# A change to a kernel

A Trainium2 kernel in Tile. Each change is traced through the code before it is run; then its result is given, and at the end why.

## The inputs

From the reference program:

~~~python
D_MODEL = 1024
BATCH = 1
SEQ = 512
DEPTH = 2
HEAD_DIM = 64
MLA_HEADS = 8
MLA_Q_RANK = 256
MLA_KV_RANK = 128
MLA_NOPE = 64
MLA_ROPE = 32
MLA_V = 64
DSA_HEADS = 4
IDX_HEADS = 8
IDX_DIM = 32
DSA_TOPK_MAX = 256
DIL_CONFIGS = ((128, 1), (512, 4), (2048, 16))
DIL_HEADS = 4
MIX_WIDTH = (MLA_HEADS + DSA_HEADS + DIL_HEADS) * HEAD_DIM
ROPE_THETA = 500000.0
ROT_HEAD_DIMS = HEAD_DIM // 4
ROT_IDX_DIMS = IDX_DIM // 4
Q_BLOCK = 128
N_GROUPS = 4
EXPERTS_PER_GROUP = 8
TOP_K_IN_GROUP = 2
EXPERT_HIDDEN = 256
DEEPNORM_ALPHA = (2.0 * DEPTH) ** 0.25
DEEPNORM_BETA = (8.0 * DEPTH) ** -0.25
LN_EPS = 1e-5
RMS_EPS = 1e-6
NEG_INF = -1e30
IN_SPLITS = (MLA_Q_RANK, MLA_KV_RANK, MLA_ROPE,
             DSA_HEADS * HEAD_DIM, HEAD_DIM, HEAD_DIM,
             IDX_HEADS * IDX_DIM, IDX_DIM, IDX_HEADS,
             3 * len(DIL_CONFIGS) * DIL_HEADS * HEAD_DIM)
IN_COLS = sum(IN_SPLITS)
kernel_name = "hybrid_mla_dsa_dilated_hmoe_deepnorm"
def setup_inputs(seed: int = 0) -> dict:
    key = jax.random.key(seed)
    ks = jax.random.split(key, 20)
    def nrm(k, shape, scale):
        return jax.random.normal(k, shape, jnp.float32) * scale
    x = nrm(ks[0], (BATCH, SEQ, D_MODEL), 1.0)
    positions = (jax.random.randint(ks[1], (BATCH, 1), 0, 4096, dtype=jnp.int32)
                 + jnp.arange(SEQ, dtype=jnp.int32)[None, :])
    G, E, F = N_GROUPS, EXPERTS_PER_GROUP, EXPERT_HIDDEN
    return {
        "x": x,
        "positions": positions,
        "w_in": nrm(ks[2], (DEPTH, D_MODEL, IN_COLS), D_MODEL ** -0.5),
        "mla_q_norm": 1.0 + nrm(ks[3], (DEPTH, MLA_Q_RANK), 0.02),
        "mla_kv_norm": 1.0 + nrm(ks[4], (DEPTH, MLA_KV_RANK), 0.02),
        "mla_w_uq": nrm(ks[5], (DEPTH, MLA_Q_RANK, MLA_HEADS * (MLA_NOPE + MLA_ROPE)), MLA_Q_RANK ** -0.5),
        "mla_w_ukv": nrm(ks[6], (DEPTH, MLA_KV_RANK, MLA_HEADS * (MLA_NOPE + MLA_V)), MLA_KV_RANK ** -0.5),
        "w_o": nrm(ks[7], (DEPTH, MIX_WIDTH, D_MODEL), MIX_WIDTH ** -0.5 * DEEPNORM_BETA),
        "ln1_g": 1.0 + nrm(ks[8], (DEPTH, D_MODEL), 0.02),
        "ln1_b": nrm(ks[9], (DEPTH, D_MODEL), 0.02),
        "router_group_w": nrm(ks[10], (DEPTH, D_MODEL, G), D_MODEL ** -0.5),
        "router_group_b": nrm(ks[11], (DEPTH, G), 0.01),
        "router_expert_w": nrm(ks[12], (DEPTH, G, D_MODEL, E), D_MODEL ** -0.5),
        "router_expert_b": nrm(ks[13], (DEPTH, G, E), 0.01),
        "expert_w_gate": nrm(ks[14], (DEPTH, G, E, D_MODEL, F), D_MODEL ** -0.5),
        "expert_w_up": nrm(ks[15], (DEPTH, G, E, D_MODEL, F), D_MODEL ** -0.5),
        "expert_w_down": nrm(ks[16], (DEPTH, G, E, F, D_MODEL), F ** -0.5 * DEEPNORM_BETA),
        "ln2_g": 1.0 + nrm(ks[17], (DEPTH, D_MODEL), 0.02),
        "ln2_b": nrm(ks[18], (DEPTH, D_MODEL), 0.02),
    }
def setup_inputs(seed=0):
    import zlib
    import numpy as np
    out = dict(_drawn_inputs(seed))
    spreads = {}
    factors = {'mla_q_norm': 8.0, 'mla_kv_norm': 8.0, 'router_group_b': 7.206, 'router_expert_b': 7.43}
    for name, (base, spread) in spreads.items():
        noise = np.random.default_rng([zlib.crc32(name.encode()), seed]).standard_normal(out[name].shape)
        drawn = base * np.exp(spread * noise) if base else spread * noise
        out[name] = __import__('jax').numpy.asarray(drawn.astype(out[name].dtype))
    for name, factor in factors.items():
        out[name] = (out[name] * factor).astype(out[name].dtype)
    return out
~~~

## The kernel

This version passes the check below. Parts that the changes do not touch are left out, as marked.

~~~python
import numpy as np
from contextlib import ExitStack
import concourse.bass as bass
import concourse.tile as tile
from concourse import mybir
F32 = mybir.dt.float32
F32R = mybir.dt.float32r
BF = mybir.dt.bfloat16
I32 = mybir.dt.int32
AF = mybir.ActivationFunctionType
OP = mybir.AluOpType
AX = mybir.AxisListType
D, S, DEPTH = 1024, 512, 2
NT = S // 128
NK = D // 128
# ... lines 16 to 21 left out
NE, FH, CAP = 32, 256, 64
MAX_ITEMS = 16
UNIT = 3072
# ... lines 25 to 53 left out
def trunk(tc, a, out, dbg=None):
    nc = tc.nc
    V, A, G, PE, SP = nc.vector, nc.scalar, nc.gpsimd, nc.tensor, nc.sync
    dbg = dbg or {}
    es = ExitStack()
    with es:
        cp = es.enter_context(tc.tile_pool(name="cp", bufs=1))
        small = es.enter_context(tc.tile_pool(name="small", bufs=2))
        slots = es.enter_context(tc.tile_pool(name="slots", bufs=4))
        raws = es.enter_context(tc.tile_pool(name="raws", bufs=1))
# ... lines 64 to 66 left out
        dr = es.enter_context(tc.tile_pool(name="dr", bufs=2, space=bass.MemoryType.DRAM))
        def bank(tag):
            return ps.tile([128, 512], F32, name=tag, tag=tag)
        turn = {}
        def copy(o, i, key="c", pattern="AV", scale=None):
            n = turn.get(key, 0)
            turn[key] = n + 1
            e = pattern[n % len(pattern)]
            if e == "A":
                A.activation(o, i, AF.Copy, scale=1.0 if scale is None else scale)
            elif scale is None:
                (V if e == "V" else G).tensor_copy(o, i)
            else:
                (V if e == "V" else G).tensor_scalar(o, i, scale, None, op0=OP.mult)
        def mm(o, l, r, start, stop):
            return PE.matmul(o, l, r, start=start, stop=stop, skip_group_check=True)
# ... lines 83 to 87 left out
        def cc(name):
            return cst[:, CO[name][0] - KEPT:CO[name][1] - KEPT]
        ident = cc("ident")
# ... lines 91 to 144 left out
            RAW[0] = raws.tile([128, UNIT], F32, name="raw", tag="raw")
# ... lines 146 to 175 left out
            (V if e_lo == "V" else G).tensor_tensor(lo, x, hi.bitcast(F32), OP.subtract)
# ... lines 177 to 195 left out
        def norm_rows(j):
            gb = cp.tile([128, 2, D], F32, name="gb", tag="gb")
# ... lines 198 to 201 left out
        for l in range(DEPTH):
# ... lines 203 to 211 left out
            if l == 0:
# ... lines 213 to 215 left out
                for h in range(4):
                    load_quarter(Wc[0, 0], w_in_src(0, 0), h, 328, "G")
                    xr = at.tile([128, 2, S], F32, name="u", tag="u" if h < 3 else "G", bufs=3)
# ... lines 219 to 229 left out
            def project(c, i, dests, tag="acc"):
                n = chunks[c][1]
                acc = bank(tag)
# ... lines 233 to 283 left out
            lv = cp.tile([128, 2, NK, 2], F32, name="lv", tag="lv", bufs=2)
# ... lines 285 to 288 left out
            rw = cp.tile([128, NK, 36], F32, name="rw", tag="rw")
# ... lines 290 to 426 left out
            def unit(kind, name):
                if kind == "X":
                    return xroom[:, 0:UNIT]
                pool, tag, bufs = dict(U=(slots, "U", 4), A=(ums, "Um", 3), R=(raws, "raw", 1), m=(units["m"], "m", 2), T=(units["m"], "T", 2))[kind]
                return pool.tile([128, UNIT], F32, name=name, tag=tag, bufs=bufs)
# ... lines 432 to 445 left out
            y2 = dr.tile([S, D], F32, name="y2", tag="y2")
# ... lines 447 to 476 left out
            m0 = causalb.unsqueeze(1).to_broadcast([128, 2, 128])
            m1 = bfc[:, 1:3].unsqueeze(1).to_broadcast([128, 2, 2, 128])
            m12 = bfc[:, 2:4].unsqueeze(2).to_broadcast([128, 2, 2, 128])
# ... lines 480 to 485 left out
            q2 = at.tile([128, 4, S], F32R, name="q2", tag="G", bufs=3)
            k2 = at.tile([128, 2, S], F32R, name="k2", tag="u", bufs=3)
            G.tensor_copy(k2[:, 0], kB)
            G.tensor_tensor(k2[:, 1], kB, k2[:, 0].bitcast(F32), OP.subtract)
            for f in range(2):
                hi, lo = slice(64 * f, 64 * f + 64), slice(64 - 64 * f, 128 - 64 * f)
                A.activation(q2[hi, f::2], qB[hi], AF.Copy)
                G.tensor_tensor(q2[lo, f::2], qB[hi], q2[hi, f::2].bitcast(F32), OP.subtract)
            while pend:
                pend.pop(0)()
            for i in range(NT):
                for f in range(2):
                    dil_unit(i, [(1, f), (1, f + 2), (2, f), (2, f + 2)], m12, (128 * i, 128))
                for g in (1, 2):
                    V.tensor_reduce(out=stC[:, g, i, 1], in_=dp[:, 3584 + 2048 * (g - 1) + 512 * i:4096 + 2048 * (g - 1) + 512 * i].rearrange("p (h k) -> p h k", h=4), op=OP.add, axis=AX.X)
            d1 = dr.tile([S, 2, 8], F32, name="d1", tag="d1")
            for g in (1, 2):
                SP.dma_start(d1[:, g - 1].rearrange("(p r) c -> p r c", r=NT), stC[:, g].rearrange("p r a h -> p r (a h)"))
            stN = small.tile([128, NT, 2, 8], F32, name="stN", tag="stN", bufs=1)
            SP.dma_start(stN, d1.rearrange("(t p) g c -> p t g c", p=128))
            wt = small.tile([128, 5, NT, 4], F32, name="wt", tag="wt", bufs=1)
            wp = small.tile([128, NT, 2, 4], F32, name="wp", tag="wp", bufs=1)
            def dil_weights():
# ... lines 509 to 512 left out
                for g in range(3):
                    V.tensor_tensor(wt[:, g], wt[:, 3], negs[g], OP.subtract)
                A.activation(wt[:, 0:3], wt[:, 0:3], AF.Exp)
# ... lines 516 to 520 left out
                wb = small.tile([128, NT, 2, 4], F32, name="wb", tag="wb", bufs=1)
# ... lines 522 to 525 left out
                SP.dma_start(d2.rearrange("(t p) g c -> p t g c", p=128), wb)
                SP.dma_start(wp, d2.rearrange("(p r) g c -> p r g c", r=NT))
# ... lines 528 to 540 left out
            def attention(heads, product, v, units, finish):
                os_ = {}
                for i in range(NT):
# ... lines 544 to 546 left out
                    for hs in us:
                        def scores(i=i, n=n, hs=hs, PT=PT):
                            nh = len(hs)
                            s = bank("S" if turn_no() % 2 else "acc")
                            for j, h in enumerate(hs):
                                product(i, h, s[:, n * j:n * j + n])
                            sv = s[:, :n * nh].rearrange("p (h k) -> p h k", h=nh)
                            st = small.tile([128, 3, 2], F32, name="st4", tag="st4", bufs=6)
                            V.tensor_reduce(out=st[:, 0, :nh], in_=sv, op=OP.max, axis=AX.X, negate=True)
                            pt = ring("P")
                            for j, h in enumerate(hs):
                                A.activation(pt[:, n * j:n * j + n], s[:, n * j:n * j + n], AF.Exp, bias=st[:, 0, j:j + 1],
                                             accum_out=st[:, 1, j:j + 1])
                            V.reciprocal(st[:, 2, :nh], st[:, 1, :nh])
                            for j, h in enumerate(hs):
# ... lines 562 to 564 left out
                        def turn_(i=i, n=n, hs=hs, PT=PT):
                            pt = PT[hs]
                            for j, h in enumerate(hs):
                                PT[h] = ring("PT")
                                transposes(PT[h][:, :n], [pt[:, n * j + 128 * b:n * j + 128 * b + 128] for b in range(i + 1)],
                                           128, None, "A")
                        def values(i=i, PT=PT):
                            if not os_:
                                for p in range(heads // 2):
                                    os_[p] = bank("o")
                            for j in range(i + 1):
                                for h in range(heads):
                                    r = 64 * (h % 2)
                                    mm(os_[h // 2][r:r + 64, 128 * i:128 * i + 128], v(h, j), PT[h][:, 128 * j:128 * j + 128],
# ... lines 579 to 583 left out
            def dsa_product(i, h, s):
                n, q = 128 * (i + 1), q2[:, h, 128 * i:128 * i + 128]
                mm(s, q, k2[:, 0, :n], True, False)
                mm(s, q, k2[:, 1, :n], False, False)
                mm(s, identb, sel[i] if i else causalb, False, True)
            oB = at.tile([128, 2, S], F32, name="oB", tag="u", bufs=3)
            attention(4, dsa_product, lambda h, j: vB[:, j, :],
                      lambda i: [(0, 2), (1, 3)] if i < 2 else [(h,) for h in range(4)],
                      lambda o, p: A.activation(oB[:, p], o, AF.Copy))
            stages.insert(5, (dil_weights, nothing, nothing))
            oC = at.tile([128, 2, S], F32, name="oC", tag="u", bufs=3)
            for p in range(2):
                ob = {}
                for i in range(NT):
# ... lines 598 to 610 left out
                    def values(p=p, i=i, PT=PT, nb=nb, ob=ob):
                        if not ob:
                            ob[0], ob[1] = bank("o"), bank("o")
                        for b in range(nb):
                            for h in (2 * p, 2 * p + 1):
                                r = 64 * (h % 2)
                                mm(ob[0][r:r + 64, 128 * i:128 * i + 128], vC[:, 0, i - nb + 1 + b, 64 * h:64 * h + 64],
                                   PT[h][:, 128 * b:128 * b + 128], b == 0, b == nb - 1)
                        for g in (1, 2):
                            for h in (2 * p, 2 * p + 1):
                                r = 64 * (h % 2)
                                mm(ob[1][r:r + 64, 128 * i:128 * i + 128], vC[:, g, i, 64 * h:64 * h + 64],
                                   PT[h][:, 128 * (nb + g - 1):128 * (nb + g)], g == 1, g == 2)
                        if i == NT - 1:
                            A.activation(oC[:, p], ob[0], AF.Copy)
# ... lines 626 to 631 left out
            def outputs():
                OH[0] = xhp.tile([128, 2, NK, S], F32R, name="oh", tag="xh")
# ... lines 634 to 638 left out
            def latent_v():
                wuv = ring("PT")
                SP.dma_start(wuv, a["w_uv"][l])
                for i in range(NT):
                    t = bank("acc")
                    mm(t, cT[:, 2, 128 * i:128 * i + 128], wuv, True, True)
                    copy(vA[:, i], t, "va")
            def latent_rope():
                UB[0] = ums.tile([128, 6, S], F32R, name="ub", tag="Um")
                uqr = UB[1] = at.tile([128, NT, MLA_H, 32], F32, name="uqr", tag="u", bufs=3)
                for i in range(NT):
                    t = bank("acc")
                    for k in range(2):
                        mm(t[:, :256], cT[:, k, 128 * i:128 * i + 128], wqr[0][:, k], k == 0, k == 1)
                    copy(uqr[:, i].rearrange("p h d -> p (h d)"), t[:, :256], "uq")
                for h in (0, 4):
                    rope(at, uqr[:, :, h:h + 4], "m", G)
            def latent_room():
                ks = at.tile([128, 2, 2, S], F32R, name="k", tag="G", bufs=3), UB[0][:, 0:4].rearrange("p (r h) s -> p r h s", r=2)
                for j, k in enumerate(ks):
                    q = at.tile([128, 2, 2, S], F32R, name="q", tag="G", bufs=3)
                    QK[j], QK[j + 2] = (q, k), (q, k)
                    kp = kpe[64:96].unsqueeze(1).to_broadcast([32, 2, S])
                    split(k[64:96, 0], k[64:96, 1], kp, "A", "G")
            def latent_qk(p):
                wq = at.tile([128, 2, 128], F32, name="wq", tag="wq", bufs=2)
                SP.dma_start(wq, a["w_uq"][l, p])
                wk = at.tile([128, 128], F32, name="wk", tag="wk", bufs=2)
                SP.dma_start(wk, a["w_uk"][l, p])
                q, k = QK[p]
                t = bank("acc")
                for j in range(2):
                    mm(t, wq[:, j], cT[:, j], j == 0, j == 1)
                for h in range(2):
                    split(q[0:64, 0, h], q[0:64, 1, h], t[64 * h:64 * h + 64])
                t = bank("acc")
                mm(t, wk, cT[:, 2], True, True)
                for h in range(2):
                    split(k[0:64, 0, h], k[0:64, 1, h], t[64 * h:64 * h + 64])
            def latent_ropeT(p):
                q, t = QK[p][0], bank("T")
                for i in range(NT):
                    PE.transpose(t[:64, 128 * i:128 * i + 128], UB[1][:, i, 2 * p:2 * p + 2].rearrange("p h d -> p (h d)"), ident)
                for h in range(2):
                    split(q[64:96, 0, h], q[64:96, 1, h], t[32 * h:32 * h + 32])
            def latent_product(p):
                def product(i, h, s):
                    c, n = slice(128 * i, 128 * i + 128), 128 * (i + 1)
                    q, k = QK[p]
                    for j, (tq, tk) in enumerate(((0, 0), (0, 1), (1, 0))):
                        mm(s, q[:96, tq, h, c], k[:96, tk, h, :n], j == 0, False)
                    mm(s[:, c], identb, causalb, False, True)
                return product
            UB, wqr = {}, {}
            def load_rope():
                wqr[0] = ring("PT", (2, 256))
                SP.dma_start(wqr[0], a["w_uqr"][l])
# ... lines 696 to 702 left out
            for p in range(MLA_H // 2):
                at0 = len(stages)
                attention(2, latent_product(p), lambda h, j, p=p: vA[:, j, 128 * p + 64 * h:128 * p + 64 * h + 64],
                          lambda i: [(0, 1)] if i < 2 else [(0,), (1,)], lambda o, _, p=p: finish(o, p))
# ... lines 707 to 710 left out
            Lg = small.tile([128, NT, 36], F32, name="Lg", tag="Lg", bufs=1)
            rwg = cp.tile([128, NK, 36], F32, name="rwg", tag="rwg")
            V.tensor_tensor(rwg, rw, lv[:, 0, :, 0:1].to_broadcast([128, NK, 36]), OP.mult)
            rwb = ring("P", (NK, 36))
            V.tensor_tensor(rwb, rw, lv[:, 0, :, 1:2].to_broadcast([128, NK, 36]), OP.mult)
            rs2 = small.tile([128, 2, 36], F32, name="rs2", tag="rs2", bufs=1)
            for j, r in enumerate((rwb, rwg)):
                V.tensor_reduce(out=rs2[:, j], in_=r.rearrange("p k c -> p c k"), op=OP.add, axis=AX.X)
            t = bank("S")
            mm(t[:, 0:72], onesf.to_broadcast([128, 128]), rs2.rearrange("p a c -> p (a c)"), True, True)
            V.tensor_tensor(rb, rb, t[:, :36], OP.add)
            rsum = small.tile([128, 36], F32, name="rsum", tag="rsum", bufs=1)
            V.tensor_copy(rsum, t[:, 36:72])
            yn, zT, bst = {}, {}, {}
            def out_proj(i, c, c0, c1):
                acc = bank("acc")
                mm3(acc[:, :c1 - c0], lambda k: oh[:, 0, k, 128 * i:128 * i + 128],
                    lambda k: oh[:, 1, k, 128 * i:128 * i + 128], Wo[c], 0, c1 - c0)
                V.scalar_tensor_tensor(yn[i][:, c0:c1], yn[i][:, c0:c1], ALPHA, acc[:, :c1 - c0],
# ... lines 730 to 735 left out
            for i in range(NT):
                if i % 2 == 0:
                    yg = at.tile([128, 2, D], F32, name="yn", tag="G", bufs=3)
                yn[i] = yg[:, i % 2]
                SP.dma_start(yn[i], a["xn"][:, i, :] if l == 0 else res_dram[128 * i:128 * i + 128, :])
# ... lines 741 to 744 left out
            A.activation(gb1.rearrange("p a d -> p (a d)"), gb1.rearrange("p a d -> p (a d)"), AF.Copy, scale=0.5)
            load_next(2)
            for i in range(NT):
                out_proj(i, 1, 384, 768)
                bst[i] = small.tile([128, 2, 6], F32, name="bst", tag="bst", bufs=4)
                V.bn_stats(bst[i][:, 0], yn[i][:, 0:512])
                if i == 0:
                    zg = at.tile([128, 2, NK, 128], F32, name="zg", tag="G", bufs=3)
                zT[i] = zg[:, i] if i < 2 else at.tile([128, NK, 128], F32, name="zT", tag="u", bufs=3)
# ... lines 754 to 756 left out
            for i in range(NT):
# ... lines 758 to 764 left out
                t = bank("S")
                for k in range(NK):
                    mm(t[:, :36], zT[i][:, k], rwg[:, k], k == 0, k == NK - 1)
                mv = norm_scale(bst[i], LN_EPS)
                lt = small.tile([128, 36], F32, name="lt", tag="lt")
                V.scalar_tensor_tensor(lt, rsum, mv[:, 0:1], t[:, :36], op0=OP.mult, op1=OP.subtract)
                V.scalar_tensor_tensor(Lg[:, i], lt, mv[:, 3:4], rb, op0=OP.mult, op1=OP.add)
                V.tensor_tensor(mv[:, 4:5], mv[:, 0:1], mv[:, 3:4], OP.mult)
                A.activation(z, z, AF.Identity, scale=mv[:, 2:3], bias=mv[:, 4:5])
                A.dma_start(xd[128 * i:128 * i + 128, :], z)
            xroom = xhp.tile([128, 2 * NK * S], F32, name="xroom", tag="xh")
            def sm(shape, name, dt=F32):
                return small.tile([128] + shape, dt, name=name, tag=name, bufs=1)
            def first_max(x, n, hot, m, scr):
                sh = [128, NT, n]
                V.tensor_reduce(out=m, in_=x, op=OP.max, axis=AX.X)
                V.tensor_tensor(hot, x, m.unsqueeze(2).to_broadcast(sh), OP.is_equal)
                c = cc("cand")[:, 0:n].unsqueeze(1).to_broadcast(sh)
                V.tensor_tensor(hot, hot, c, OP.mult)
                V.tensor_reduce(out=scr, in_=hot, op=OP.min, axis=AX.X)
                V.tensor_tensor(hot, c, scr.unsqueeze(2).to_broadcast(sh), OP.is_equal)
# ... lines 786 to 789 left out
            V.tensor_tensor(pe_, Lg[:, :, 0:4], gm.unsqueeze(2).to_broadcast([128, NT, 4]), OP.subtract)
            sel4 = sm([NT, 4, 8], "sel4")
            V.tensor_tensor(sel4, Lg[:, :, 4:36].rearrange("p t (g e) -> p t g e", g=4),
                            ghot.unsqueeze(3).to_broadcast([128, NT, 4, 8]), OP.mult)
            le = sm([NT, 8], "le")
            V.tensor_reduce(out=le, in_=sel4.rearrange("p t g e -> p t e g"), op=OP.add, axis=AX.X)
# ... lines 796 to 802 left out
            V.tensor_scalar(hot, hot, TAKEN, None, op0=OP.is_equal)
            selb = small.tile([128, NT, 8, 4], BF, name="selb", tag="selb", bufs=1)
            gb = ghot.unsqueeze(2).to_broadcast([128, NT, 8, 4])
            V.tensor_tensor(selb, gb, hot.unsqueeze(3).to_broadcast([128, NT, 8, 4]), OP.mult)
            warm(20)
            selb = selb.rearrange("p t e g -> p t (e g)")
            pos = bank("S")
            for i in range(NT):
                for j in range(i):
                    mm(pos[:, NE * i:NE * i + NE], onesb, selb[:, j], j == 0, False)
                mm(pos[:, NE * i:NE * i + NE], trib, selb[:, i], i == 0, True)
            for j in range(NT):
                mm(pos[:, 128:128 + NE], onesb, selb[:, j], j == 0, j == NT - 1)
            warm(10)
            posm = sm([NT, NE], "posm")
            V.scalar_tensor_tensor(posm, pos[:, 0:128].rearrange("p (t e) -> p t e", t=NT), 1.0, selb, op0=OP.add, op1=OP.mult)
            def gate_up(w, k):
                return w[0][:, 512 * k:512 * k + 512] if k < 6 else w[1][:, 512 * (k - 6):512 * (k - 6) + 512]
            def down(w, f, n):
                c = 1024 + 1024 * f + 512 * n
                return w[1][:, c:c + 512]
            def slot_rows(rv):
                r = small.tile([128, 1], F32, name="rr", tag="rr", bufs=8)
                ri = small.tile([128, 1], I32, name="ri", tag="ri", bufs=8)
                V.tensor_scalar(r, rv[:, 0:1], 0.5, 4096.0, op0=OP.is_lt, op1=OP.mult)
                V.scalar_tensor_tensor(ri, rv[:, 0:1], -1.0, r, op0=OP.add, op1=OP.add)
                V.tensor_tensor(rv[:, 1:2], rv[:, 1:2], rv[:, 2:3], OP.add)
                return ri, rv[:, 1:2]
# ... lines 831 to 834 left out
            def gathered(ri, n=128):
                xr = carve(xroom, UNIT + D * (turns["x"] % 2), [D])
                turns["x"] += 1
                G.indirect_dma_start(out=xr[0:n], out_offset=None, in_=xd, in_offset=bass.IndirectOffsetOnAxis(ap=ri[0:n], axis=0),
                                     bounds_check=S - 1, oob_is_err=False)
                return xr
            def turned(xr):
                xg = mo.tile([128, NK, 128], F32, name="xg", tag="xg", bufs=2)
                for h in range(2):
                    t = bank("acc")
                    for j in range(4):
                        k = 4 * h + j
                        PE.transpose(t[:, 128 * j:128 * j + 128], xr[:, 128 * k:128 * k + 128], ident)
                    for j in range(4):
                        k, o = 4 * h + j, t[:, 128 * j:128 * j + 128]
                        if h:
                            A.activation(xg[:, k], o, AF.Identity, scale=lv[:, 0, k, 0:1], bias=lv[:, 0, k, 1:2])
                        else:
                            V.tensor_scalar(xg[:, k], o, lv[:, 0, k, 0:1], lv[:, 0, k, 1:2], op0=OP.mult, op1=OP.add)
                return xg
            def half_rows(xr, n=128, y=None):
                y = row_room() if y is None else y
                V.tensor_tensor(y[0:n], xr[0:n], gb1[0:n, 0], OP.mult)
                V.tensor_tensor(y[0:n], y[0:n], gb1[0:n, 1], OP.add)
                return y
            def next_half(p1):
                if p1 in XR:
                    with tc.issue_after(last_on["h"].ins):
                        HR[p1] = half_rows(XR.pop(p1), y=y_last if p1 == NE // 2 - 1 else None)
                    fetch(p1 + 2)
            halves_ = ((0, 64), (64, 128))
            def experts_up(xg, w):
                gu = bank("S")
                for k in range(NK):
                    for j, (c0, c1) in enumerate(halves_):
                        last_on["up"] = mm(gu[c0:c1], xg[:, k, c0:c1], gate_up(w[j], k), k == 0, k == NK - 1)
                return gu
            def experts_mid(gu):
                h = cp.tile([128, FH], F32, name="h", tag="rwg")
                A.activation(h, gu[:, 0:FH], AF.Silu)
                last_on["h"] = V.tensor_tensor(h, h, gu[:, FH:2 * FH], OP.mult)
                return h
            def experts_down(h, w, rows, y, p1):
                hT = cp.tile([128, 2, 128], F32, name="hT", tag="rw")
                transposes(hT.rearrange("p a b -> p (a b)"), [h[:, 0:128], h[:, 128:256]], 128, None, "V")
                next_half(p1)
                if w_next:
                    w_next.pop()()
                o = [bank("o") for _ in range(2)]
                for f in range(2):
                    for n in range(2):
                        for j, (c0, c1) in enumerate(halves_):
                            last_on["PE"] = mm(o[n][c0:c1], hT[:, f, c0:c1], down(w[j], f, n), f == 0, f == 1)
                for n in range(2):
                    c = slice(512 * n, 512 * n + 512)
                    last_on["V"] = V.scalar_tensor_tensor(y[:, c], o[n], rows[1], y[:, c], op0=OP.mult, op1=OP.add)
                return y
            def added(y, rows):
                return G.indirect_dma_start(out=y2, out_offset=bass.IndirectOffsetOnAxis(ap=rows[0], axis=0), in_=y,
                                            in_offset=None, bounds_check=S - 1, oob_is_err=False, compute_op=OP.add)
            RI, XR, XG, HR = {}, {}, {}, {}
            def hots(b):
                P = cp.tile([128, NT, 4, CAP], F32R, name="oneh", tag="oneh")
                for i in range(NT):
                    last_on["hot"] = V.tensor_tensor(P[:, i], posm[:, i, 4 * b:4 * b + 4].unsqueeze(2).to_broadcast([128, 4, CAP]),
                                    cc("slot")[:, 0:CAP].unsqueeze(1).to_broadcast([128, 4, CAP]), OP.is_equal)
                return P
            def lists(b, P=None):
                Pf = (P or hots(b)).rearrange("p t e s -> p t (e s)")
                for q in range(2):
                    t = bank("T")
                    e0 = 4 * b + 2 * q
                    for i in range(NT):
                        mm(t[:, 0:6], Pf[:, i, 128 * q:128 * q + 128], tok[:, i, :, e0:e0 + 2], i == 0, i == NT - 1)
                    rv = small.tile([128, 3], F32, name="rv", tag="rv", bufs=8)
                    V.tensor_copy(rv[0:64], t[0:64, 0:6:2])
                    V.tensor_copy(rv[64:128], t[64:128, 1:6:2])
                    RI[2 * b + q] = slot_rows(rv)
                return Pf
# ... lines 914 to 919 stand in the diff
                ptop = sm([NT], "ptop")
                V.tensor_reduce(out=ptop, in_=pe_, op=OP.add, axis=AX.X)
                V.tensor_tensor(le, le, m8[:, :, 0:1].to_broadcast([128, NT, 8]), OP.subtract)
                A.activation(le, le, AF.Exp)
                V.tensor_tensor(le, le, hot, OP.mult)
                m2 = sm([NT], "m2")
                V.tensor_reduce(out=m2, in_=le, op=OP.add, axis=AX.X)
                V.scalar_tensor_tensor(ptop, ptop, ALPHA, m2, op0=OP.mult, op1=OP.mult)
                V.reciprocal(ptop, ptop)
                V.tensor_tensor(le, le, ptop.unsqueeze(2).to_broadcast([128, NT, 8]), OP.mult)
                wt_ = small.tile([128, NT, 8, 4], F32, name="wt_", tag="sel4", bufs=1)
                V.tensor_tensor(wt_, gb, le.unsqueeze(3).to_broadcast([128, NT, 8, 4]), OP.mult)
                wt_ = wt_.rearrange("p t e g -> p t (e g)")
                tok = sm([NT, 3, NE], "tok", F32R)
                G.tensor_copy(tok[:, :, 0], cc("row").unsqueeze(2).to_broadcast([128, NT, NE]))
                V.tensor_copy(tok[:, :, 1], wt_)
                V.tensor_tensor(tok[:, :, 2], wt_, tok[:, :, 1].bitcast(F32), OP.subtract)
            lists(0, made)
            for p in range(2):
                fetch(p)
            attn.__exit__(None, None, None)
            moe = tc.tile_pool(name=f"moe{l}", bufs=1, reuse_waits="tile")
            mo = units["m"] = moe.__enter__()
            load_next(3)
            XG[0], HR[0] = turned(XR[0]), half_rows(XR.pop(0))
            lists(1)
            fetch(2)
            cnt, eid = sm([NE], "cnt"), sm([MAX_ITEMS], "eid")
            ni, ends = sm([1, NE], "ni"), sm([2, NE], "ends")
            end = ends[:, 1]
            eidi, ctr = sm([MAX_ITEMS + 1], "eidi", I32), sm([1], "ctr")
            V.tensor_copy(cnt, pos[:, 128:128 + NE])
            def pieces():
                over = cp.tile([128, 7, NE], F32, name="over", tag="rwg")
                V.tensor_tensor(over, cnt.unsqueeze(1).to_broadcast([128, 7, NE]),
                                cc("far").unsqueeze(2).to_broadcast([128, 7, NE]), OP.is_gt)
                V.tensor_reduce(out=ni[:, 0], in_=over.rearrange("p a e -> p e a"), op=OP.add, axis=AX.X)
                V.tensor_copy(ends[:, 0], ni[:, 0])
                for e in range(5):
                    d = 1 << e
                    s_, d_ = ends[:, e % 2], ends[:, (e + 1) % 2]
                    V.tensor_copy(d_[:, :d], s_[:, :d])
                    V.tensor_tensor(d_[:, d:], s_[:, d:], s_[:, :NE - d], OP.add)
                for i in (slice(0, 8), slice(8, MAX_ITEMS)):
                    it = cp.tile([128, 8, NE], F32, name="it", tag="rwg")
                    V.tensor_tensor(it, end.unsqueeze(1).to_broadcast([128, 8, NE]),
                                    cc("item")[:, i].unsqueeze(2).to_broadcast([128, 8, NE]), OP.is_le)
                    V.tensor_reduce(out=eid[:, i], in_=it, op=OP.add, axis=AX.X)
# ... lines 968 to 1044 stand in the diff
            def next_weights():
                with tc.issue_after(last_on["h"].ins):
                    Wc[l + 1, 0] = load_pair(w_in_src(l + 1, 0), chunks[0][1], "V")
            def sums():
                overflow()
                yus = [unit("A", "yt") for _ in range(2)]
                for j in range(2):
                    SP.dma_start(yus[j][:, 2 * D:3 * D], a["ln_rows"][l:l + 1, 1, j].to_broadcast([128, D]))
                for j in range(2):
                    yu = carve(yus[j], 0, [2, D])
                    for i in range(2):
                        yts.append(yu[:, i])
                        r = 256 * j + 128 * i
                        y2d = SP.dma_start(yu[:, i], y2[r:r + 128, :])
                return [yu[:, 2 * D:3 * D] for yu in yus], y2d
            for p in range(NE // 2):
                w = (EW.pop(2 * p), EW.pop(2 * p + 1))
                if p == PL:
                    gb2, y2d = sums()
                gu = experts_up(XG.pop(p), w)
                load_next()
                h = experts_mid(gu)
                if p < PL:
                    with tc.issue_after(last_on["up"].ins):
                        XG[p + 1] = turned(XR[p + 1])
                elif not last:
                    raw_room()
                    w_next.append(next_weights)
                if p % 2 == 0 and p // 2 + 2 < NE // 4:
                    Pf = lists(p // 2 + 2)
                    if p // 2 + 2 == NE // 4 - 1:
                        transposes(pT.rearrange("p a b -> p (a b)"), [Pf[:, i, 128:256].bitcast(F32) for i in range(NT)], 128)
                rows = RI.pop(p)
                y = experts_down(h, w, rows, HR.pop(p), p + 1)
                load_next()
                if p < PL:
                    st = added(y, rows)
                    if p % 2:
                        tc.declare_no_dep(st.ins, st0.ins, reason="a token has one group: the two pairs of a batch share no row")
# ... lines 1084 to 1089 stand in the diff
            halves = [slice(0, 512), slice(512, 1024)]
            zb = {}
            for i in range(NT):
                zb[i] = [bank(("acc", "S", "o")[i % 3]) for _ in halves]
                for t, c in zip(zb[i], halves):
                    if last:
                        mm(t, ident, yts[i][:, c], True, False)
                    mm(t, pT[:, i], y_last[:, c], not last, True)
            for i in range(NT):
                z = yts[i]
                src = [z[:, c] for c in halves] if not last else zb[i]
                if not last:
                    for t, c in zip(zb[i], halves):
                        V.tensor_tensor(z[:, c], z[:, c], t, OP.add)
                st = small.tile([128, 2, 6], F32, name="bst", tag="bst", bufs=4)
                for h in range(2):
                    V.bn_stats(st[:, h], src[h])
                mv = norm_scale(st, LN_EPS / ALPHA ** 2)
                for t, c in zip(src, halves):
                    V.scalar_tensor_tensor(z[:, c], t, mv[:, 0:1], gb2[0][:, c], op0=OP.subtract, op1=OP.mult)
                for c in halves if i in (0, 3) else [slice(0, 1024)]:
                    V.scalar_tensor_tensor(z[:, c], z[:, c], mv[:, 2:3], gb2[1][:, c], op0=OP.mult, op1=OP.add)
                if last:
                    for c in halves if i == 3 else [slice(0, 1024)]:
                        SP.dma_start(out[0, 128 * i:128 * i + 128, c], z[:, c])
                    continue
                SP.dma_start(res_dram[128 * i:128 * i + 128, :], z)
                for h in range(2):
                    t = bank("T")
                    for j in range(4):
                        k = 4 * h + j
                        PE.transpose(t[:, 128 * j:128 * j + 128], z[:, 128 * k:128 * k + 128], ident)
                    split(*(XH[l + 1][:, r, 4 * h:4 * h + 4, 128 * i:128 * i + 128] for r in range(2)),
                          t.rearrange("p (k n) -> p k n", k=4))
                if i == 0:
                    with tc.issue_after(y2d.ins):
                        Wc[l + 1, 1] = load_pair(w_in_src(l + 1, 1), chunks[1][1], "VG")
            moe.__exit__(None, None, None)
def layout(x, positions, w_in, mla_q_norm, mla_kv_norm, mla_w_uq, mla_w_ukv, w_o, ln1_g, ln1_b,
           router_group_w, router_group_b, router_expert_w, router_expert_b,
           expert_w_gate, expert_w_up, expert_w_down, ln2_g, ln2_b):
    L = DEPTH
    f = {}
    f["consts"] = constants()
    pos = positions.reshape(S)
    f["pos"] = pos.reshape(NT, 128).T
    x2 = x.reshape(S, D)
    f["xT"] = x2.T.reshape(NK, 128, S).transpose(1, 0, 2)
    f["xn"] = x2.reshape(NT, 128, D).transpose(1, 0, 2)
# ... lines 1139 to 1160 left out
    f["ln_cols"] = ln.reshape(L, 2, 2, NK, 128).transpose(0, 4, 1, 3, 2)
    f["rw"] = rows(np.concatenate([router_group_w, router_expert_w.transpose(0, 2, 1, 3).reshape(L, D, 32)], 2))
# ... lines 1163 to 1165 left out
    gu = np.concatenate([ex(expert_w_gate, 8), ex(expert_w_up, 8)], -1).reshape(L, NE, 128, 4096)
    d = ex(expert_w_down, 2).reshape(L, NE, 128, 2048)
    f["w_e"] = np.stack([gu[..., :3072], np.concatenate([gu[..., 3072:], d], -1)], 2)
# ... lines 1169 to 1180 left out
~~~

## The check

Each version is built for the chip and then run in the instruction-level simulator with its race detector on. The run must end, and the outputs must be finite and agree with the reference within bounds. A version can fail by a data race, a semaphore race, a deadlock, NaN or inf, wrong values, a read of memory that it has not written, or a refusal by the build. The simulator fills memory that was never written with NaN and refuses most reads of bytes that still belong to an earlier tile. Tile gives a tile its slot at its first write; tiles of one tag take their slots in the order in which the code first writes them, while other ready work may be reordered; a deadlock over slots is found when the kernel is built.

## Change 1, to the kernel above

~~~diff
--- before.py
+++ after.py
@@ -914,6 +914,8 @@
             def fetch(p):
                 if p < NE // 2:
                     XR[p] = gathered(RI[p][0])
+                elif p == NE // 2:
+                    XR[p] = gathered(RIP[0], 64)
             made = hots(0)
             with tc.issue_after(last_on["hot"].ins):
                 A.activation(pe_, pe_, AF.Exp)
@@ -968,77 +970,85 @@
                 V.tensor_scalar(eidi[:, :MAX_ITEMS], eid, float(NE - 1), None, op0=OP.min)
                 V.tensor_copy(eidi[:, MAX_ITEMS:], end[:, NE - 1:NE])
                 V.memset(ctr, 0.0)
+            def piece_list():
+                h16 = small.tile([128, 2, MAX_ITEMS], F32, name="h16", tag="h16", bufs=1)
+                V.tensor_scalar(h16[:, 0], cc("item"), ctr[:, 0:1], None, op0=OP.is_equal)
+                V.tensor_tensor(h16[:, 0], h16[:, 0], eid, OP.mult)
+                cur = small.tile([128, 4], F32, name="cur", tag="cur", bufs=1)
+                V.tensor_reduce(out=cur[:, 0:1], in_=h16[:, 0], op=OP.add, axis=AX.X)
+                h32 = small.tile([128, 2, NE], F32, name="h32", tag="h32", bufs=1)
+                V.tensor_scalar(h32[:, 0], cc("exp"), cur[:, 0:1], None, op0=OP.is_equal)
+                V.tensor_tensor(h32[:, 1], end, ni[:, 0], OP.subtract)
+                V.tensor_tensor(h32[:, 1], h32[:, 1], h32[:, 0], OP.mult)
+                V.tensor_reduce(out=cur[:, 1:2], in_=h32[:, 1], op=OP.add, axis=AX.X)
+                V.tensor_tensor(cur[:, 2:3], ctr, cur[:, 1:2], OP.subtract)
+                V.tensor_scalar(cur[:, 3:4], cur[:, 2:3], float(-CAP), float(-CAP), op0=OP.mult, op1=OP.add)
+                pm = small.tile([128, 2, NT, NE], F32, name="pm", tag="pm", bufs=1)
+                hb = h32[:, 0].unsqueeze(1).to_broadcast([128, NT, NE])
+                V.tensor_tensor(pm[:, 0], posm, hb, OP.mult)
+                V.tensor_tensor(pm[:, 1], tok[:, :, 1].bitcast(F32), tok[:, :, 2].bitcast(F32), OP.add)
+                V.tensor_tensor(pm[:, 1], pm[:, 1], hb, OP.mult)
+                pr = small.tile([128, 2, NT], F32, name="pr", tag="pr", bufs=1)
+                V.tensor_reduce(out=pr, in_=pm, op=OP.add, axis=AX.X)
+                V.tensor_scalar(pr[:, 0], pr[:, 0], cur[:, 3:4], None, op0=OP.add)
+                rd = small.tile([128, NT, 4], F32R, name="rd", tag="rd", bufs=1)
+                V.tensor_copy(rd[:, :, 0::3], cc("row").unsqueeze(2).to_broadcast([128, NT, 2]))
+                V.tensor_copy(rd[:, :, 1], pr[:, 1])
+                V.tensor_tensor(rd[:, :, 2], pr[:, 1], rd[:, :, 1].bitcast(F32), OP.subtract)
+                V.tensor_scalar(ctr, ctr, 1.0, None, op0=OP.add)
+                P = cp.tile([128, NT, 2, CAP], F32R, name="oneh", tag="oneh")
+                for i in range(NT):
+                    V.tensor_scalar(P[:, i], cc("slot")[:, 0:CAP].unsqueeze(1).to_broadcast([128, 2, CAP]), pr[:, 0, i:i + 1], None, op0=OP.is_equal)
+                t = bank("T")
+                for i in range(NT):
+                    mm(t[:, 0:4], P[:, i].rearrange("p a s -> p (a s)"), rd[:, i], i == 0, i == NT - 1)
+                rv = small.tile([128, 3], F32, name="rv", tag="rv", bufs=8)
+                V.tensor_copy(rv, t[:, 0:3])
+                ri, wr = slot_rows(rv)
+                return ri, wr
+            def piece_weights(er, w):
+                for u in range(2):
+                    SP.dma_start(w[u], a["w_e"][l, bass.ds(er, 1), u].rearrange("o p f -> p (o f)"))
+            def piece(w, ri, wr, xr):
+                two = (slice(0, 64), slice(64, 128))
+                t = bank("acc")
+                for k in range(NK):
+                    PE.transpose(t[:, 64 * k:64 * k + 64], xr[0:64, 128 * k:128 * k + 128], ident[0:64, 0:64])
+                xg = mo.tile([128, NK, CAP], F32, name="xg", tag="xg", bufs=2)
+                gb = [lv[:, 0, :, b:b + 1].to_broadcast([128, NK, CAP]) for b in range(2)]
+                V.tensor_tensor(xg, t.rearrange("p (k s) -> p k s", k=NK), gb[0], OP.mult)
+                V.tensor_tensor(xg, xg, gb[1], OP.add)
+                gu = bank("S")
+                for k in range(NK):
+                    for h, c in enumerate(two):
+                        mm(gu[c, 0:FH], xg[:, k], gate_up(w, k)[:, FH * h:FH * h + FH], k == 0, k == NK - 1)
+                hh = cp.tile([128, FH], F32, name="h", tag="rwg")
+                A.activation(hh[0:64], gu[0:64, 0:FH], AF.Silu)
+                V.tensor_tensor(hh[0:64], hh[0:64], gu[64:128, 0:FH], OP.mult)
+                hT = cp.tile([128, 2, CAP], F32, name="hT", tag="rw")
+                t = bank("T")
+                for f in range(2):
+                    PE.transpose(t[:, 64 * f:64 * f + 64], hh[0:64, 128 * f:128 * f + 128], ident[0:64, 0:64])
+                copy(hT.rearrange("p a b -> p (a b)"), t[:, 0:128], "t")
+                o = bank("o")
+                for f in range(2):
+                    for h, c in enumerate(two):
+                        mm(o[c], hT[:, f], down(w, f, h), f == 0, f == 1)
+                y = half_rows(xr, 64)
+                V.scalar_tensor_tensor(y[0:64, 0:512], o[0:64], wr[0:64], y[0:64, 0:512], op0=OP.mult, op1=OP.add)
+                V.scalar_tensor_tensor(y[0:64, 512:1024], o[64:128], wr[64:128], y[0:64, 512:1024], op0=OP.mult, op1=OP.add)
+                G.indirect_dma_start(out=y2, out_offset=bass.IndirectOffsetOnAxis(ap=ri[0:64], axis=0), in_=y[0:64], in_offset=None,
+                                     bounds_check=S - 1, oob_is_err=False, compute_op=OP.add)
+            def expert_of(item):
+                return SP.value_load(eidi[0:1, bass.ds(item, 1)], min_val=0, max_val=NE - 1)
             def overflow():
-                n_items = nc.values_load(eidi[0:1, MAX_ITEMS:MAX_ITEMS + 1], min_val=0, max_val=MAX_ITEMS)
-                with tc.For_i(0, n_items) as item:
-                    er = SP.value_load(eidi[0:1, bass.ds(item, 1)], min_val=0, max_val=NE - 1)
-                    w = [unit("T", "w") for _ in range(2)]
-                    for u in range(2):
-                        SP.dma_start(w[u], a["w_e"][l, bass.ds(er, 1), u].rearrange("o p f -> p (o f)"))
-                    h16 = small.tile([128, 2, MAX_ITEMS], F32, name="h16", tag="h16", bufs=1)
-                    V.tensor_scalar(h16[:, 0], cc("item"), ctr[:, 0:1], None, op0=OP.is_equal)
-                    V.tensor_tensor(h16[:, 0], h16[:, 0], eid, OP.mult)
-                    cur = small.tile([128, 4], F32, name="cur", tag="cur", bufs=1)
-                    V.tensor_reduce(out=cur[:, 0:1], in_=h16[:, 0], op=OP.add, axis=AX.X)
-                    h32 = small.tile([128, 2, NE], F32, name="h32", tag="h32", bufs=1)
-                    V.tensor_scalar(h32[:, 0], cc("exp"), cur[:, 0:1], None, op0=OP.is_equal)
-                    V.tensor_tensor(h32[:, 1], end, ni[:, 0], OP.subtract)
-                    V.tensor_tensor(h32[:, 1], h32[:, 1], h32[:, 0], OP.mult)
-                    V.tensor_reduce(out=cur[:, 1:2], in_=h32[:, 1], op=OP.add, axis=AX.X)
-                    V.tensor_tensor(cur[:, 2:3], ctr, cur[:, 1:2], OP.subtract)
-                    V.tensor_scalar(cur[:, 3:4], cur[:, 2:3], float(-CAP), float(-CAP), op0=OP.mult, op1=OP.add)
-                    pm = small.tile([128, 2, NT, NE], F32, name="pm", tag="pm", bufs=1)
-                    hb = h32[:, 0].unsqueeze(1).to_broadcast([128, NT, NE])
-                    V.tensor_tensor(pm[:, 0], posm, hb, OP.mult)
-                    V.tensor_tensor(pm[:, 1], tok[:, :, 1].bitcast(F32), tok[:, :, 2].bitcast(F32), OP.add)
-                    V.tensor_tensor(pm[:, 1], pm[:, 1], hb, OP.mult)
-                    pr = small.tile([128, 2, NT], F32, name="pr", tag="pr", bufs=1)
-                    V.tensor_reduce(out=pr, in_=pm, op=OP.add, axis=AX.X)
-                    V.tensor_scalar(pr[:, 0], pr[:, 0], cur[:, 3:4], None, op0=OP.add)
-                    rd = small.tile([128, NT, 4], F32R, name="rd", tag="rd", bufs=1)
-                    V.tensor_copy(rd[:, :, 0::3], cc("row").unsqueeze(2).to_broadcast([128, NT, 2]))
-                    V.tensor_copy(rd[:, :, 1], pr[:, 1])
-                    V.tensor_tensor(rd[:, :, 2], pr[:, 1], rd[:, :, 1].bitcast(F32), OP.subtract)
-                    V.tensor_scalar(ctr, ctr, 1.0, None, op0=OP.add)
-                    P = cp.tile([128, NT, 2, CAP], F32R, name="oneh", tag="oneh")
-                    for i in range(NT):
-                        V.tensor_scalar(P[:, i], cc("slot")[:, 0:CAP].unsqueeze(1).to_broadcast([128, 2, CAP]), pr[:, 0, i:i + 1], None, op0=OP.is_equal)
-                    two = (slice(0, 64), slice(64, 128))
-                    t = bank("T")
-                    for i in range(NT):
-                        mm(t[:, 0:4], P[:, i].rearrange("p a s -> p (a s)"), rd[:, i], i == 0, i == NT - 1)
-                    rv = small.tile([128, 3], F32, name="rv", tag="rv", bufs=8)
-                    V.tensor_copy(rv, t[:, 0:3])
-                    ri, wr = slot_rows(rv)
-                    xr = gathered(ri, 64)
-                    t = bank("acc")
-                    for k in range(NK):
-                        PE.transpose(t[:, 64 * k:64 * k + 64], xr[0:64, 128 * k:128 * k + 128], ident[0:64, 0:64])
-                    xg = mo.tile([128, NK, CAP], F32, name="xg", tag="xg", bufs=2)
-                    gb = [lv[:, 0, :, b:b + 1].to_broadcast([128, NK, CAP]) for b in range(2)]
-                    V.tensor_tensor(xg, t.rearrange("p (k s) -> p k s", k=NK), gb[0], OP.mult)
-                    V.tensor_tensor(xg, xg, gb[1], OP.add)
-                    gu = bank("S")
-                    for k in range(NK):
-                        for h, c in enumerate(two):
-                            mm(gu[c, 0:FH], xg[:, k], gate_up(w, k)[:, FH * h:FH * h + FH], k == 0, k == NK - 1)
-                    hh = cp.tile([128, FH], F32, name="h", tag="rwg")
-                    A.activation(hh[0:64], gu[0:64, 0:FH], AF.Silu)
-                    V.tensor_tensor(hh[0:64], hh[0:64], gu[64:128, 0:FH], OP.mult)
-                    hT = cp.tile([128, 2, CAP], F32, name="hT", tag="rw")
-                    t = bank("T")
-                    for f in range(2):
-                        PE.transpose(t[:, 64 * f:64 * f + 64], hh[0:64, 128 * f:128 * f + 128], ident[0:64, 0:64])
-                    copy(hT.rearrange("p a b -> p (a b)"), t[:, 0:128], "t")
-                    o = bank("o")
-                    for f in range(2):
-                        for h, c in enumerate(two):
-                            mm(o[c], hT[:, f], down(w, f, h), f == 0, f == 1)
-                    y = half_rows(xr, 64)
-                    V.scalar_tensor_tensor(y[0:64, 0:512], o[0:64], wr[0:64], y[0:64, 0:512], op0=OP.mult, op1=OP.add)
-                    V.scalar_tensor_tensor(y[0:64, 512:1024], o[64:128], wr[64:128], y[0:64, 512:1024], op0=OP.mult, op1=OP.add)
-                    G.indirect_dma_start(out=y2, out_offset=bass.IndirectOffsetOnAxis(ap=ri[0:64], axis=0), in_=y[0:64], in_offset=None,
-                                         bounds_check=S - 1, oob_is_err=False, compute_op=OP.add)
+                with tc.If(n_items > 0):
+                    piece(*first_piece, XR.pop(NE // 2))
+                    with tc.For_i(1, n_items) as item:
+                        w = [unit("T", "w") for _ in range(2)]
+                        piece_weights(expert_of(item), w)
+                        ri, wr = piece_list()
+                        piece(w, ri, wr, gathered(ri, 64))
             last, PL, w_next, yts = l == DEPTH - 1, NE // 2 - 1, [], []
             pT = mo.tile([128, NT, 128], F32, name="pT", tag="pT")
             y_last = mo.tile([128, D], F32, name="y_last", tag="y_last")
@@ -1084,6 +1094,14 @@
                     st0 = st
                 if p == 3:
                     pieces()
+                    n_items = nc.values_load(eidi[0:1, MAX_ITEMS:MAX_ITEMS + 1], min_val=0, max_val=MAX_ITEMS)
+                    er = SP.value_load(eidi[0:1, 0:1], min_val=0, max_val=NE - 1)
+                if p == 5:
+                    RIP = piece_list()
+                if p == PL - 2:
+                    wp_ = [unit("m", "w"), unit("A", "w")]
+                    piece_weights(er, wp_)
+                    first_piece = wp_, *RIP
             if not last:
                 XH[l + 1] = xhp.tile([128, 2, NK, S], F32R, name="xh", tag="xh")
                 res_dram = dr.tile([S, D], F32, name="res_dram", tag="res_dram")
~~~

### Trace

1. The diff in order.
 - `fetch`: a new branch at p = 16 gathers 64 rows by `RIP[0]` into `XR[16]` (a slice of `xroom`).
 - `piece_list`: the list arithmetic of the old loop body. Tags h16, cur, h32, pm, pr, rd, oneh, rv, rr, ri; one "T" bank; `ctr` += 1.
 - `piece_weights`: two DMAs from `w_e` on SP.
 - `piece`: the old expert arithmetic. Tags xg, rwg, rw; banks acc, S, T, o; accumulates into `y2`.
 - `overflow`: an If around one `piece`, and a `For_i` from 1.
 - Main loop: register loads at p = 3, `piece_list` at p = 5, weights into one "m" and one "Um" slot at p = 13.

2. Names and first reads. `fetch` reads `RIP`, which is bound at p = 5. Calls are `fetch(0)`, `fetch(1)`, `fetch(2)`, then `fetch(p1 + 2)` with p1 = p + 1. Thus p = 0 calls fetch(3), p = 12 calls fetch(15), p = 13 calls fetch(16), p = 14 calls fetch(17), which does nothing. The new branch is first taken eight trips after `RIP` exists. `first_piece` is bound at p = 13, and `overflow` runs from `sums()` at p = 15. `n_items` and `er` are bound at p = 3, after `pieces()` writes `eidi`. Every name precedes its use.

3. Does `XR[16]` disturb the pair loop? At p = 15 `sums()` runs before `experts_down`, so `XR.pop(NE // 2)` has removed key 16 by the time `next_half(16)` tests `if p1 in XR`. No stray `half_rows` is traced. At p = 14 the key tested is 15, which is the genuine pair.

4. The row slots. `UNIT + D * (turns["x"] % 2)` gives floats 3072..4095 and 4096..5119 of `xroom`, which holds 8192. Gather 14 uses one parity, 15 the other, 16 the first again. Is row set 14 finished? At p = 13 `turned(XR[14])` is traced before `experts_down`, and `next_half(14)` reads it in `half_rows` before `fetch(16)`. Both reads precede the new write and Tile tracks the overlap. The loop's gather takes the other parity, holding set 15, which `turned` and `half_rows` consumed at p = 14. Set 16 therefore survives until `piece`.

5. The item count `ctr`. `pieces()` clears it each layer. At p = 5 `piece_list` sees 0, builds piece 0, leaves 1. Loop trip item 1 sees 1 and leaves 2; with 16 items the last trip is item 15 and sees 15. `expert_of(item)` indexes `eidi` at the same item, so weights and rows agree. For piece 0, `er` reads `eidi[0:1, 0:1]`, also item 0.

6. No overflow items: all `ends` are 0, so `eid` counts 32. `eidi` is clamped to 31, and the weight DMA stays inside `w_e`. In `piece_list`, cur[0] = 32, `h32` is expected to match no expert, so pm is 0 and pr[:, 0] = -64. No slot number is -64 if slots run from small nonnegative numbers, as the gathering of step 4 requires. The list matmul gives 0, and `slot_rows` gives 0 - 1 + 4096 = 4095. This exceeds `bounds_check=S - 1` with `oob_is_err=False`, so no row moves. The slot keeps old finite data and the If skips the piece.

7. Small tags held longer. `RIP` keeps one ri and one rv, bufs=8, from p = 5 to p = 15. Numbering a layer's allocations: lists 0 to 4 give 0..9, `RIP` is 10, lists 5 to 7 give 11..16, the loop gives 17. At p = 10, pairs 10 to 13, `RIP`, and new 14 and 15 are live: seven of eight. Tile 17 would take the place of 9, used at p = 9. Tile 18 is in the next layer, after `overflow`. Eight suffices.

8. Tag "oneh" has one slot. `lists(4)` uses it at p = 4, `piece_list` at p = 5, `lists(5)` at p = 6. The last `Pf`, batch 7 at p = 10, feeds the `pT` transposes, and the next writer is in the loop at p = 15. No reader is cut off. The bufs=1 tags h16 through rd have all their readers within one call. Of `piece_list`, only ri and the weight column leave it.

9. Operands. P[:, i] is [128, 2, 64], so both halves of the 128 output rows carry the 64 slots; `rd` has four columns, `t[:, 0:4]`. wr covers 128 rows, giving `wr[0:64]` and `wr[64:128]`. In `piece`, eight 64-column transposes fill a 512-column bank; `o[c]` puts two column halves on different partition halves of one bank, each its own quadrants. The Trainium skill's PSUM page scopes `first_mm` clearing to bank × quadrants, so interleaved groups there do not clear each other. Vector takes one PSUM input in each instruction, and GpSimd only gathers and scatters SBUF and DRAM.

10. Weight slots. `unit("m")` and `unit("A")` replace two "T" units for the first piece. At p = 13 after `experts_down`, pair 13's four units are done. Could wp_ wait for a slot whose reader follows the If, namely pair 15? The order in which `load_next` cycles the kinds is left out, so the holders cannot be named. Printed counts are U 4, A 3, R 1, m 2, T 2, X 1 = 13; pairs 14 and 15 need 8, leaving 5. Two are taken here. `sums()` then wants two "Um" units, whose bufs are 3, so one wp_ unit plus two yt units fit exactly. No printed line forms a cycle; this place remains the exposed one. Space: every tag written already has its pool slot, provided "m" is used by the loads, which its kind entry suggests.

11. Registers and control flow. `nc.values_load` at p = 3 waits for `eidi` from Vector; `pieces()` depends on `cnt` and constants, nothing later, so no engine waits on its own later work. Inside the If, `n_items` is at least 1, and `For_i(1, 1)` runs no trip, as the old `For_i(0, 0)` had to. All engines hold the count, so they take the If together before any loop barrier.

12. When the If is skipped, wp_ and the gather have no executed reader. Their slots are still released through tracked accesses, the DMA writes among them, before yt or the next `xh` tile writes. The Tile language gives semaphores for RAW, WAR and WAW. How it counts waits made within an untaken branch is not printed.

13. Accumulation on `y2`. `piece` is traced after `added` at p = 14, and `y2d` after `overflow`. `declare_no_dep` names only `st` and `st0`, so the piece's accumulate keeps its dependence on earlier ones. The DMA page warns that unordered accumulates lose additions; here the tracked `y2` dependence supplies the completion waits. Between loop trips the back edge drains.

14. Weighing. Values, indices and row slots hold from first trip to last. The riskiest new accesses are the wp_ loads at p = 13; the count of 13 units against 8 held is the nearest closing line, with the cycling order unseen. A slot deadlock is the leading alternative, then a race about the untaken branch. The forecast is that the version passes.

Verdict before the run: it passes the check (chance of passing: 75 in 100).

### Result

The version deadlocked.

~~~text
DeadlockException: Deadlock detected!
Tile ctr_9257 (needed by I-9632, InstMemset from kernel.py::972) is waiting for a slot of tag 'ctr' (without tag= or offset=, a tile's tag is its name) of pool 'small' (bufs=1); all of that tag's slots are held by ctr_3843.
Tile tok_9146 (needed by I-9147, InstTensorCopy from kernel.py::936) is waiting for a slot of tag 'tok' (without tag= or offset=, a tile's tag is its name) of pool 'small' (bufs=1); all of that tag's slots are held by tok_3732.
Tile gb_8678 (needed by I-8679, InstDMACopy from kernel.py::198) is waiting for a slot of tag 'gb' (without tag= or offset=, a tile's tag is its name) of pool 'cp' (bufs=1); all of that tag's slots are held by gb_3264.
Tile xg_5207 (needed by I-5197, BassTileConditionalBlock from kernel.py::1045) is waiting for a slot of tag 'xg' (without tag= or offset=, a tile's tag is its name) of pool 'moe0' (bufs=2); only 1 of that tag's slots is held (by xg_5156), but this control-flow block can't start until as many are free as its body uses.
Tile w_8686 (needed by I-8688, InstDMACopy from kernel.py::443) is waiting for a slot of tag 'raw' of pool 'raws' (bufs=1); all of that tag's slots are held by raw_5393.
If the tiles on a line above must be live at the same time, raise bufs= for their tag or give some of them another tag.
  line 1195, in kernel: with tile.TileContext(nc) as tc:
~~~

## Trying a fix

The message's line on `xg_5207` is the root. It says that tag 'xg' of pool 'moe0' (bufs=2) has 1 slot held, by xg_5156, and that the block of line 1045 waits for as many as its body uses. The held tile is likely `XG[15]`: `turned` writes it at p = 14, and its reader `experts_up(XG.pop(p))` comes after `sums()`, hence after `overflow`. That reader also needs a bank of tag S, which the block writes first. The old loop body wrote one `xg`. The change nests `For_i(1, n_items)` in `tc.If(n_items > 0)`, so one block writes `xg` twice and needs both slots. The ctr, tok, gb and raw lines likely follow. A repair must let each block need one `xg`. Splitting the blocks takes no space and also keeps rwg and rw at one tile each.

~~~diff
--- before.py
+++ after.py
@@ -1045,4 +1045,5 @@
                 with tc.If(n_items > 0):
                     piece(*first_piece, XR.pop(NE // 2))
+                with tc.If(n_items > 1):
                     with tc.For_i(1, n_items) as item:
                         w = [unit("T", "w") for _ in range(2)]
~~~

The first block now needs one `xg`, which is the slot that pair 15 leaves free, and the second block takes the same slot after it. The same items run, since the loop has a trip only when `n_items` exceeds 1. No tile is added. The remaining risk is a fault that this one hid: the left-out unit cycling around `wp_`, or a wait that counts on an untaken branch. A pass is the likelier outcome. Chance of passing: 77 in 100.

The patched version passed the check.

The pass confirms that two sibling blocks get their slots, with `wp_` left as it was; the patched version was not run on a chip. It cures the fault. The try's "A repair must let each block need one `xg`" is too strict: the message also offers more `bufs=` or another tag, and neither was run. The patch gives up no prefetch, only a shared outer block, and adds a branch. The run does not show whether the new `n_items > 1` guard is needed, or whether an untaken branch ran. The try reads the raw line through left-out loading code, hence its "likely".

## Why change 1 failed

The rule that decides the case comes from the message: where a control-flow block's tiles of a tag are all first written inside it, it starts only when as many slots of that tag are free as its whole body uses, never more than `bufs`. A nested block belongs to that body, so two calls of `piece` under one `If` count together, and `XG[15]` is read only after them. Before the change the body wrote one `xg`, and the slot beside `XG[15]` served it.

On a chip. The build stops while the instructions are being ordered, so no program exists and nothing reaches a chip.

The trace in hindsight. Step 10 looked for a slot cycle only among the weight units and called that place "the exposed one"; step 14 repeated this. Its sentence "No printed line forms a cycle" is false: the printed `If` holds two calls of `piece`, each writing an `xg`, and stands before the read of `XG[15]`. No step counted tag `xg`: step 1 lists it, and step 9 checks only operands. Step 11 took the nested blocks as pure control flow and did not ask which slots must be free before the block can start. The printed code allowed the count.

Step 10's "fit exactly" is a sum of tag counts and not evidence about the block; the patched version keeps those units and passes. Step 12's doubt about the untaken branch is not what the message reports. The patched version keeps the `If`, but whether the check ran it untaken is not printed.

To carry over. When code moves into an `If` or `For_i`, add up per tag the slots the whole body's tiles can use, nested blocks included and never more than bufs, and compare with bufs minus the slots held by other tiles, which the body does not use, still to be read after the block.
